# A change to a kernel

A Trainium2 kernel in Tile. Each change is traced through the code before it is run; then its result is given, and at the end why.

## The inputs

From the reference program:

~~~python
D_MODEL = 1024
BATCH = 1
SEQ = 1024
DEPTH = 1
HEAD_DIM = 64
ATTN_GROUPS = ((128, 1), (512, 4), (2048, 16))
ATTN_HEADS_PER_GROUP = 4
ATTN_HEADS = ATTN_HEADS_PER_GROUP * len(ATTN_GROUPS)
ATTN_WIDTH = ATTN_HEADS * HEAD_DIM
BAND_BLOCK = 128
RET_HEADS = 6
RET_QK_DIM = 64
RET_V_DIM = 128
RET_QK_WIDTH = RET_HEADS * RET_QK_DIM
RET_V_WIDTH = RET_HEADS * RET_V_DIM
RET_CHUNK = 128
MEM_LEN = 256
MEM_HEADS = 4
MEM_HEAD_DIM = 128
MEM_WIDTH = MEM_HEADS * MEM_HEAD_DIM
N_BRANCHES = 3
IN_WIDTH = 3 * ATTN_WIDTH + 2 * RET_QK_WIDTH + 2 * RET_V_WIDTH + MEM_WIDTH
D_FF = 2816
CONV_WIDTH = 3
ROPE_THETA = 10000.0
EPS = 1e-6
NEG_INF = -1e30
kernel_name = 'hybrid_dilated_retention_memory_encoder'
_first_inputs = setup_inputs
_narrow_inputs = setup_inputs
~~~

The reference program's inputs, by name, type and shape:

~~~text
x: float32 [1, 1024, 1024]
mem: float32 [1, 256, 1024]
g_mix: float32 [1, 1024]
w_in: float32 [1, 1024, 5120]
w_mem_kv: float32 [1, 1024, 1024]
g_mem: float32 [1, 1024]
ret_decay_fwd: float32 [1, 6]
ret_decay_bwd: float32 [1, 6]
g_ret: float32 [1, 768]
w_proj_attn: float32 [1, 768, 1024]
w_proj_ret: float32 [1, 768, 1024]
w_proj_mem: float32 [1, 512, 1024]
w_gate: float32 [1, 1024, 3072]
b_gate: float32 [1, 3072]
w_out: float32 [1, 1024, 1024]
g_ffn: float32 [1, 1024]
w_up: float32 [1, 1024, 5632]
conv_w: float32 [1, 3, 5632]
conv_b: float32 [1, 5632]
w_down: float32 [1, 2816, 1024]
g_final: float32 [1024]
~~~

## The kernel

This version passes the check below. Parts that the changes do not touch are left out, as marked.

~~~python
from contextlib import ExitStack
import numpy as np
import concourse.bass as bass
import concourse.tile as tile
from concourse import mybir
from concourse.masks import make_identity
from concourse._compat import with_exitstack
F32 = mybir.dt.float32
F32R = mybir.dt.float32r
AF = mybir.ActivationFunctionType
ALU = mybir.AluOpType
AX = mybir.AxisListType
P = 128
D = 1024
S = 1024
KT = D // P
NT = S // P
MEM = 256
DFF = 2816
NEG = -1e30
EPS = 1e-6
AH_W = 768
# ... lines 23 to 28 stand in the diff
    inv = f32(10000.0) ** (-(np.arange(0, 64, 2, dtype=f32) / f32(64)))
    ang = np.arange(S, dtype=f32)[:, None] * inv[None, :].astype(f32)
    cos, sin = np.cos(ang).T.astype(f32), np.sin(ang).T.astype(f32)
    cosT = np.tile(cos, (4, 1))
    sinT = np.concatenate([-sin, sin, -sin, sin], 0)
    i = np.arange(P)[:, None]
    j = np.arange(2 * P)[None, :]
# ... lines 36 to 55 left out
def merge(a, b):
    out, i, j = [], 0, 0
    while i < len(a) or j < len(b):
        if j >= len(b) or (i < len(a) and i * len(b) <= j * len(a)):
            out.append(a[i])
            i += 1
        else:
            out.append(b[j])
            j += 1
    return out
def run(steps):
    for s in steps:
        s()
def tile_chunks(w, blocks):
    return np.stack([
        w[r0:r0 + nr, c0:c0 + n].reshape(nr // P, P, n).transpose(1, 0, 2).reshape(P, -1)
        for r0, nr, c0, n in blocks
    ])
def mixer_blocks():
    r = []
    qkv = lambda j: [("i", 0, D, OFF_QR + P * j, P), ("i", 0, D, OFF_KR + P * j, P),
# ... lines 77 to 89 stand in the diff
    for g in range(DFF // 256 + 1):
        if g < DFF // 256:
            for b in (2 * g, 2 * g + 1):
                r += [("u", 0, D, b * P, P), ("u", 0, D, DFF + b * P, P)]
        if g > 0:
            r += [("d", 256 * (g - 1), 256, 0, 512), ("d", 256 * (g - 1), 256, 512, 512)]
    return r
def col_blocks(w, c0, n):
    return tile_chunks(w, [(0, w.shape[0], c0 + P * i, P) for i in range(n)])
def lay_out(i):
    w_in, kv, up, down = (i[n][0] for n in ("w_in", "w_mem_kv", "w_up", "w_down"))
    pick = {"i": w_in, "m": kv, "u": up, "d": down}
    cols = lambda v: np.asarray(v).reshape(-1, P).T
    f, b = i["ret_decay_fwd"][0], i["ret_decay_bwd"][0]
    top = np.arange(P)[:, None] < 64
    vec = [cols(i["g_mix"]), cols(i["g_mem"]), cols(i["g_ret"]), cols(i["b_gate"]), cols(i["g_ffn"]),
# ... lines 106 to 122 left out
def encoder_block(ctx: ExitStack, tc: tile.TileContext, x, mem, vec, w_mix, w_gate, w_pa, w_pr, w_pm,
                  w_out, w_mlp, g_final, t_rope, t_mask, t_ret, t_zeta, out):
    nc = tc.nc
    PS = bass.MemoryType.PSUM
    out = out[0]
    def pool(name, **kw):
        kw.setdefault("bufs", 1)
        return tc.tile_pool(name=name, reuse_waits="tile", **kw)
    cst = ctx.enter_context(tc.tile_pool(name="cst", bufs=1))
    dram = ctx.enter_context(tc.tile_pool(name="dram", bufs=1, space=bass.MemoryType.DRAM))
    ident = cst.tile([P, P], F32, name="ident")
    make_identity(nc, ident)
    vt = cst.tile([P, 248], F32, name="vec")
    gmix, gmem, gret, bgate, gffn = vt[:, 0:8], vt[:, 8:16], vt[:, 16:22], vt[:, 22:46], vt[:, 46:54]
    cw = [vt[:, 54 + 44 * i:98 + 44 * i] for i in range(3)]
    cb = vt[:, 186:230]
    nhalf = cst.tile([P, 16], F32, name="nhalf")
# ... lines 140 to 145 stand in the diff
        nc.tensor.matmul(o, lh, rl, start=False, stop=False, **kw)
        nc.tensor.matmul(o, ll, rh, start=False, stop=last, **kw)
    def hilo(hi, lo, src):
        nc.scalar.copy(hi, src)
        nc.vector.tensor_sub(lo, src, hi.bitcast(F32))
    class WStream:
        def __init__(self, wp, specs, ahead=2, raw_bufs=3, bufs=3):
            self.wp, self.specs, self.raw_bufs, self.bufs = wp, specs, raw_bufs, bufs
            self.raw, self.done = [], []
            self.i, self.ahead = 0, ahead
        def _load(self):
            src, a, b = self.specs[len(self.raw)]
            t = self.wp.tile([P, a, b], F32, name="wraw", tag="wraw", bufs=self.raw_bufs)
            nc.sync.dma_start(t, src)
            self.raw.append(t)
        def _prep(self):
# ... lines 162 to 164 left out
            _, a, b = self.specs[i]
            h = self.wp.tile([P, a, b], F32R, name="wh", tag="wh", bufs=self.bufs)
            l = self.wp.tile([P, a, b], F32R, name="wl", tag="wl", bufs=self.bufs)
# ... lines 168 to 170 left out
        def preload(self, n):
            while len(self.raw) < n:
                self._load()
        def get(self):
            i = self.i
            self.i += 1
            while len(self.raw) < min(i + 1 + self.ahead, len(self.specs)):
                self._load()
            while len(self.done) < min(i + 2, len(self.specs)):
                self._prep()
            r = self.done[i]
            self.done[i] = None
            return r
    def chunk_spec(w, i, kt):
        return (w[i].rearrange("p (k c) -> p k c", k=kt), kt, w.shape[2] // kt)
    def rstd_of(pl, ssq, n, scale, bufs=2):
        r = pl.tile([P, n], F32, name="rstd", tag="rstd", bufs=bufs)
# ... lines 188 to 204 stand in the diff
    specs = [chunk_spec(w_mix, i, nr // P) for i, (_, _, nr, _, _) in enumerate(mixer_blocks())]
    order = [(1, w_pr, 6), (0, w_pa, 6), (2, w_pm, 4)]
    for bi, wp_, kt in order:
        gt = [chunk_spec(w_gate, bi * KT + c, KT) for c in range(KT)]
        pr = [chunk_spec(wp_, c, kt) for c in range(KT)]
# ... lines 210 to 216 stand in the diff
    rn = ExitStack()
    n_p = rn.enter_context(pool("n_p", side="right"))
    nTh = [n_p.tile([P, S], F32R, name=f"nTh{k}", tag="n", bufs=16) for k in range(KT)]
    nTl = [n_p.tile([P, S], F32R, name=f"nTl{k}", tag="n", bufs=16) for k in range(KT)]
    pm = ExitStack()
    psA = pm.enter_context(pool("psA", space=PS))
    def acc():
        return psA.tile([P, HALF], F32, name="acc", tag="acc", bufs=3)
    psb = {}
    def small_ps(tag):
        return lambda: psb["pool"].tile([P, HALF], F32, name="ps" + tag, tag=tag, bufs=psb["bufs"][tag])
    pss, pst, psu, psy = (small_ps(t) for t in "stuy")
    def attn_psum(st, name, **bufs):
        psb["pool"] = st.enter_context(pool("ps_" + name, space=PS))
        psb["bufs"] = bufs
    pairs = PAIRS
    com = pm.enter_context(pool("com"))
    rope = com.tile([P, 2, S], F32, name="rope")
# ... lines 235 to 262 stand in the diff
        return com.tile([P, 18], F32, name=nm)
    na, zz, acc_ = (sm18(f"ls{i}") for i in range(3))
    ee, z2 = na, na
    nc.vector.tensor_scalar(na, lg, -1.0, None, op0=ALU.mult)
    nc.vector.tensor_tensor(na, na, lg, op=ALU.min)
    nc.scalar.activation(ee, na, AF.Exp)
# ... lines 269 to 274 left out
        nc.vector.tensor_mul(acc_, acc_, z2)
        nc.vector.tensor_scalar(acc_, acc_, 1.0 / m, None, op0=ALU.add)
    nc.vector.tensor_mul(acc_, acc_, zz)
    nc.vector.tensor_scalar(lg, lg, 0.0, None, op0=ALU.min)
    nc.vector.scalar_tensor_tensor(lg, acc_, -2.0, lg, op0=ALU.mult, op1=ALU.add)
    nc.vector.tensor_mul(zeta, zeta, lg[:, 0:12])
# ... lines 281 to 302 stand in the diff
        return t.rearrange("p (r l) -> p r l", r=dil)[:, :, h * n:(h + 1) * n]
    def perm_in(t, dil):
        return t.rearrange("p (l r) -> p r l", r=dil)
    def rotary(dst, dil=1, scale=None):
        def ev(ps, h):
            c = slice(h * HALF, (h + 1) * HALF)
            sw = com.tile([P, HALF], F32, name="sw", tag="sw", bufs=2)
            t = com.tile([P, HALF], F32, name="rt", tag="rt", bufs=1)
            for q in range(4):
                o = q ^ 1
                nc.scalar.copy(sw[q * 32:(q + 1) * 32], ps[o * 32:(o + 1) * 32])
            if scale is None:
                nc.vector.tensor_mul(t, ps, rope[:, 0, c])
                nc.vector.tensor_mul(sw, sw, rope[:, 1, c])
            else:
                nc.vector.scalar_tensor_tensor(t, ps, scale, rope[:, 0, c], op0=ALU.mult, op1=ALU.mult)
                nc.vector.scalar_tensor_tensor(sw, sw, scale, rope[:, 1, c], op0=ALU.mult, op1=ALU.mult)
            nc.vector.tensor_add(perm_out(dst, dil, h), perm_in(t, dil), perm_in(sw, dil))
        return ev
    def copy_T(dst, dil=1):
        def ev(ps, h):
            nc.scalar.copy(perm_out(dst, dil, h), perm_in(ps, dil))
        return ev
    def split_T(hi, lo):
        def ev(ps, h):
            c = slice(h * HALF, (h + 1) * HALF)
            hilo(hi[:, c], lo[:, c], ps)
# ... lines 330 to 342 stand in the diff
                box["w"] = (W.get(), W.get())
            ps = acc()
            for i in range(2):
                t = 2 * t2 + i
                for k in range(KT):
                    wh, wl = box["w"][k // 4]
                    mm3(ps[:, i * 256:(i + 1) * 256], nTh[k][:, t * P:(t + 1) * P], nTl[k][:, t * P:(t + 1) * P],
                        wh[:, k % 4], wl[:, k % 4], k == 0, k == KT - 1)
# ... lines 351 to 357 stand in the diff
            def ev(ps, h):
                if st["g"] is None:
                    st["g"] = st["pool"].tile([P, 2, S], F32, name="g", tag="g", bufs=1)
                nc.scalar.copy(st["g"][:, i, h * HALF:(h + 1) * HALF], ps)
            return ev
        return proj_T(gev(0)) + proj_T(gev(1))
    def attn_ret(j, st, bp):
        loc = {}
        def decays():
            dt = loc["dt"] = bp.tile([P, 2, P], F32, name="dt", tag="dt")
            xi = loc["xi"] = bp.tile([P, 2, 2, P], F32, name="xi", tag="xi")
            for i in range(2):
                h = 2 * j + i
                nc.vector.tensor_scalar(dt[:, i], rett[:, 1], lg[:, 6 + h:7 + h], None, op0=ALU.mult)
                nc.vector.scalar_tensor_tensor(dt[:, i], rett[:, 0], lg[:, h:h + 1], dt[:, i],
# ... lines 373 to 377 left out
            loc["st"] = [bp.tile([P, NT, P], F32, name="stt", tag="st", bufs=2) for _ in range(2)]
# ... lines 379 to 397 left out
        def kv(i, b):
            s_ = loc["st"][i]
# ... lines 400 to 413 left out
        def scan(i):
            s_ = loc["st"][i]
# ... lines 416 to 428 left out
        def chunk(i, b):
# ... lines 430 to 435 left out
            pr = bp.tile([P, 4, P], F32, name="pr", tag="pr", bufs=2)
# ... lines 437 to 455 left out
        def finish(b, i):
            yn = loc["yn"]
            h = 2 * j + i
            pt = pst()
# ... lines 460 to 470 left out
        steps = [decays, lambda: knat(0), lambda: knat(1)]
# ... lines 472 to 477 left out
    DIL = (1, 4, 16)
    def dense_attn(g, s, st):
        st["q"], st["k"] = qk_tile("q"), qk_tile("k")
        st["v"] = com.tile([P, S], F32, name="va", tag="v", bufs=2)
        return (proj_T(rotary(st["q"], DIL[g])) + proj_T(rotary(st["k"], DIL[g]))
                + proj_T(copy_T(st["v"], DIL[g])))
# ... lines 484 to 495 left out
    def attn_dil(g, s, st, ap_, stats):
        loc = {}
# ... lines 498 to 500 left out
        dil = DIL[g]
        def begin():
            loc["V"] = ap_.tile([P, 11, P], F32, name="V", tag="V")
            loc["U"] = ap_.tile([P, S], F32, name="U", tag="U", bufs=4)
# ... lines 505 to 513 left out
        def tile_s(u_):
# ... lines 515 to 521 left out
            for a in range(2):
                q0, k0, _, _ = til[2 * tp + a]
                nc.tensor.matmul(ps[:, a * w:(a + 1) * w], st["q"][r, q0:q0 + P], st["k"][r, k0:k0 + w],
                                 start=True, stop=True)
            for a in range(2):
# ... lines 527 to 529 left out
                nc.vector.tensor_tensor_reduce(out=sm[:, a], in0=ps[:, a * w:(a + 1) * w], in1=mk, scale=-0.125,
                                               scalar=3e38, op0=ALU.add, op1=ALU.min,
                                               accum_out=nm[:, i, t:t + 1])
            for a in range(2):
                t = 2 * tp + a
                nc.scalar.activation(sm[:, a], sm[:, a], AF.Exp, bias=nm[:, i, t:t + 1], scale=-1.0,
                                     accum_out=l[:, i, t:t + 1])
# ... lines 537 to 541 left out
        def tile_o(u_):
# ... lines 543 to 550 left out
            pt = ap_.tile([P, nk, 2, P], F32, name="pt_s", tag="pt_s", bufs=2)
# ... lines 552 to 568 left out
        def tail():
            stats[g] = (loc["U"], loc["nm"], loc["l"])
# ... lines 571 to 575 left out
        steps = [begin] + [lambda b=b: vnat(b) for b in range((len(starts) + 3) // 4)]
        steps += [lambda t=t: second(t) for t in range(-2, 8)] + [tail]
        return steps
    def unperm(dst, u, dil, b):
        nr = dil // 2
        o = dst.rearrange("p (l r) -> p r l", r=dil)[:, b * nr:(b + 1) * nr, :]
        nc.scalar.copy(o, u.rearrange("p (r l) -> p r l", r=nr))
# ... lines 583 to 594 stand in the diff
            for b in range(2):
                W2 = ap_.tile([P, 4, 2, 64], F32, name="lw", tag="sm", bufs=3)
                nc.vector.tensor_copy(W2, loc["lse"][:, g, :, 4 * b:4 * b + 4].rearrange("p h t -> p t h")
                                      [:, :, :, None].to_broadcast([P, 4, 2, 64]))
                ps = pst()
                for a in range(4):
                    t = 4 * b + a
                    nc.tensor.transpose(ps[:, a * P:(a + 1) * P],
                                        W2[:, a].rearrange("p a b -> p (a b)"), ident)
                if DIL[g] == 1:
                    nc.scalar.copy(L[:, b * HALF:(b + 1) * HALF], ps)
                else:
                    unperm(L, ps, DIL[g], b)
            loc["L"].append(L)
        def comb(h):
            c = slice(h * HALF, (h + 1) * HALF)
            L = [t[:, c] for t in loc["L"]]
            m = ap_.tile([P, HALF], F32, name="cm", tag="sm", bufs=3)
            z = ap_.tile([P, HALF], F32, name="cz", tag="sm", bufs=3)
            nc.vector.tensor_tensor(m, L[0], L[1], op=ALU.max)
            nc.vector.tensor_tensor(m, m, L[2], op=ALU.max)
            for g in range(3):
                nc.vector.tensor_sub(L[g], L[g], m)
                nc.scalar.activation(L[g], L[g], AF.Exp)
            nc.vector.tensor_add(z, L[0], L[1])
# ... lines 620 to 675 stand in the diff
            for a in range(2):
                c = slice((2 * b + a) * P, (2 * b + a + 1) * P)
                mm3(pv[:, a], qh[:, c], ql[:, c], kh[:, h], kl[:, h], True, True)
            ml_ = cp.tile([P, 4], F32, name="mxl", tag="mxl", bufs=3)
            mx, l = ml_[:, 0:2], ml_[:, 2:4]
            pr = cp.tile([P, 2, MEM], F32, name="pm", tag="pm", bufs=3)
            nc.vector.tensor_reduce(mx, pv, axis=AX.X, op=ALU.max)
            nc.vector.tensor_scalar(mx, mx, -sc, None, op0=ALU.mult)
            for a in range(2):
                nc.scalar.activation(pr[:, a], pv[:, a], AF.Exp, bias=mx[:, a:a + 1], scale=sc,
                                     accum_out=l[:, a:a + 1])
            nc.vector.reciprocal(l, l)
            for a in range(2):
                nc.vector.tensor_scalar(pr[:, a], pr[:, a], l[:, a:a + 1], None, op0=ALU.mult)
            loc[b] = pr
        def tile_o(b):
            pr = loc.pop(b)
            ps = pst()
            pv = ps.rearrange("p (k t q) -> p k t q", k=2, t=2)
            for a in range(2):
                for k in range(2):
                    nc.tensor.transpose(pv[:, k, a], pr[:, a, k * P:(k + 1) * P], ident)
            ph = cp.tile([P, 2, 2 * P], F32R, name="pth", tag="pth", bufs=2)
            pl = cp.tile([P, 2, 2 * P], F32R, name="ptl", tag="ptl", bufs=2)
            hilo(ph.rearrange("p k c -> p (k c)"), pl.rearrange("p k c -> p (k c)"), ps)
            if b % 2 == 0:
                loc["u"] = psu()
            u = loc["u"]
            c = slice((b % 2) * 256, (b % 2 + 1) * 256)
            d = slice(h * P, (h + 1) * P)
# ... lines 706 to 757 stand in the diff
                box["w"] = W.get()
            wh, wl = box["w"]
            ps = alloc()
# ... lines 761 to 789 stand in the diff
    def accg():
        return psG.tile([P, HALF], F32, name="accg", tag="accg", bufs=8)
    mg_p = ctx.enter_context(pool("mg"))
# ... lines 793 to 798 stand in the diff
        wh, wl = w
        kt = wh.shape[1]
        ps = accg()
        c = slice(h * HALF, (h + 1) * HALF)
        for k in range(kt):
            mm3(ps, wh[:, k], wl[:, k], rh[k][:, c], rl[k][:, c], k == 0, k == kt - 1)
# ... lines 805 to 818 stand in the diff
            yl.append(b)
# ... lines 820 to 831 stand in the diff
            w = W.get()
            sg = sgs.pop((bi, c))
            for h in range(2):
                ps = gemm(w, yh, yl, h)
                cs = slice(h * HALF, (h + 1) * HALF)
                m = mg[c][:, cs]
                if bi == order[0][0]:
                    nc.vector.tensor_mul(m, ps, sg[h])
                else:
                    nc.vector.tensor_mul(sg[h], ps, sg[h])
# ... lines 842 to 851 stand in the diff
    n2_p = ctx.enter_context(pool("n2_p"))
    n2h = [n2_p.tile([P, S], F32R, name=f"n2h{k}", tag="n2", bufs=16) for k in range(KT)]
    n2l = [n2_p.tile([P, S], F32R, name=f"n2l{k}", tag="n2", bufs=16) for k in range(KT)]
    h_p = po.enter_context(pool("h_p"))
    ssq = h_p.tile([P, NT, 4], F32, name="ssq")
    h_t = [mg_p.tile([P, D], F32, name=f"h{t}", tag="mg", bufs=8) for t in range(NT)]
    def pto():
        return psO.tile([P, HALF], F32, name="pto", tag="pto", bufs=2)
    for t in range(NT):
        nc.sync.dma_start(h_t[t], x[t * P:(t + 1) * P, :])
    for c in range(4):
        ws = (W.get(), W.get())
        rs = []
        tiles = {}
        def out_part(t, ks):
            if t not in tiles:
                tiles[t] = psO.tile([P, 256], F32, name="pso", tag="pso", bufs=6)
            for k in ks:
                wh, wl = ws[k // 4]
                mm3(tiles[t], mgh[k][:, t * P:(t + 1) * P], mgl[k][:, t * P:(t + 1) * P], wh[:, k % 4], wl[:, k % 4],
                    k == 0, k == KT - 1)
        for t in range(NT):
            if c == 0 and t % 4 == 0:
                for u in range(t, t + 4):
                    out_part(u, range(KT - 2))
            out_part(t, range(KT - 2, KT) if c == 0 else range(KT))
            ps = tiles.pop(t)
            hc = h_t[t][:, 256 * c:256 * (c + 1)]
            nc.vector.tensor_add(hc, hc, ps)
            junk = h_p.tile([P, 256], mybir.dt.bfloat16, name="junk", tag="junk", bufs=2)
            nc.scalar.activation(junk, hc, AF.Square, accum_out=ssq[:, t, c:c + 1])
# ... lines 883 to 900 stand in the diff
    psF = ctx.enter_context(pool("psF", space=PS))
    f_p = ctx.enter_context(pool("f_p", side="right"))
# ... lines 903 to 916 stand in the diff
                                       op0=ALU.mult, op1=ALU.add)
# ... lines 918 to 930 stand in the diff
            hilo(gh, gl, bb)
            r.append((gh, gl))
        return r
    def mlp_down(g, last):
        ws = (W.get(), W.get())
        for t in range(NT):
            pd = psF.tile([P, S], F32, name="psdl", tag="psup", bufs=3) if last else None
            if last:
                o = f_p.tile([P, D], F32, name="o", tag="cv", bufs=4)
                ssq = f_p.tile([P, 2], F32, name="ssq", tag="ssq", bufs=2)
            for h in range(2):
                wh, wl = ws[h]
                c = slice(h * HALF, (h + 1) * HALF)
                ps = pd[:, c] if last else psF.tile([P, HALF], F32, name="psd", tag="psd", bufs=2)
# ... lines 945 to 969 left out
def kernel(**inputs):
# ... lines 971 to 977 left out
    for name, a in lay_out({n: _np.asarray(v) for n, v in inputs.items()}).items():
        arrays[f"in_{name}_dram"] = a
        args.append(nc.dram_tensor(f"in_{name}_dram", a.shape, _mybir.dt.from_np(a.dtype), kind="ExternalInput").ap())
    for i, (shape, dtype) in enumerate(_OUTS):
        dt = _mybir.dt.from_np(_np.dtype(dtype))
        args.append(nc.dram_tensor(f"out_{i}_dram", shape, dt, kind="ExternalOutput").ap())
# ... lines 984 to 988 left out
~~~

## The check

Each version is built for the chip and then run in the instruction-level simulator with its race detector on. The run must end, and the outputs must be finite and agree with the reference within bounds. A version can fail by a data race, a semaphore race, a deadlock, NaN or inf, wrong values, a read of memory that it has not written, or a refusal by the build. The simulator fills memory that was never written with NaN and refuses most reads of bytes that still belong to an earlier tile. Tile gives a tile its slot at its first write; tiles of one tag take their slots in the order in which the code first writes them, while other ready work may be reordered; a deadlock over slots is found when the kernel is built.

## Change 1, to the kernel above

~~~diff
--- before.py
+++ after.py
@@ -23,6 +23,8 @@
 OFF_QA, OFF_KA, OFF_VA = 0, 768, 1536
 OFF_QR, OFF_KR, OFF_VR, OFF_GR, OFF_QM = 2304, 2688, 3072, 3840, 4608
 HALF = 512
+GA = 3
+GR = (3, 5, 7)
 PAIRS = [(g, s) for s in range(2) for g in range(3)]
 def shape_tables():
     f32 = np.float32
@@ -77,13 +79,12 @@
                      ("i", 0, 512, OFF_VR + 256 * j, 256), ("i", 512, 512, OFF_VR + 256 * j, 256)]
     gate = lambda j: [("i", 0, D, OFF_GR + 256 * j + P * i, P) for i in range(2)]
     dil = lambda g, s: [("i", 0, D, o + 256 * g + P * s, P) for o in (OFF_QA, OFF_KA, OFF_VA)]
+    r += [("m", 0, D, P * h, P) for h in range(4)]
+    r += [("m", 256 * q, 256, 512, 512) for q in range(4)]
+    r += [("i", 0, D, OFF_QM + P * h, P) for h in range(4)]
     r += qkv(0) + qkv(1) + gate(0) + qkv(2) + gate(1) + dil(*PAIRS[0]) + gate(2)
     for g, s in PAIRS[1:]:
         r += dil(g, s)
-    r += [("i", 0, D, OFF_QM + P * h, P) for h in range(2)]
-    r += [("m", 0, D, P * h, P) for h in range(4)]
-    r += [("m", 256 * q, 256, 512, 512) for q in range(4)]
-    r += [("i", 0, D, OFF_QM + P * h, P) for h in range(2, 4)]
     return r
 def mlp_blocks():
     r = []
@@ -140,6 +141,7 @@
     nc.gpsimd.memset(nhalf, -0.5)
     yr_d = dram.tile([768, S], F32, name="yr_d")
     ya_d = dram.tile([768, S], F32, name="ya_d")
+    ym_d = dram.tile([512, S], F32, name="ym_d")
     def mm3(o, lh, ll, rh, rl, first, last, skip=False):
         kw = dict(skip_group_check=True) if skip else {}
         nc.tensor.matmul(o, lh, rh, start=first, stop=False, **kw)
@@ -188,17 +190,20 @@
         nc.vector.tensor_scalar(r, ssq, scale, EPS, op0=ALU.mult, op1=ALU.add)
         nc.gpsimd.tensor_tensor(r, r, nhalf[:, :n], op=ALU.pow)
         return r
-    def norm_rows(pl, xt, xs):
+    def diag_of(pl, r, bufs):
+        dg = pl.tile([P, P], F32, name="dg", tag="dg", bufs=bufs)
+        nc.vector.tensor_scalar(dg, ident, r[:, 0:1], None, op0=ALU.mult)
+        return dg
+    def norm_diag(pl, xt, bufs):
         ssq = pl.tile([P, 1], F32, name="ssq", tag="ssq", bufs=2)
-        nc.scalar.activation(xs, xt, AF.Square, accum_out=ssq)
-        r = rstd_of(pl, ssq, 1, 1.0 / D)
-        nc.vector.tensor_scalar(xs, xt, r[:, 0:1], None, op0=ALU.mult)
-    def to_T(alloc, rows, gain, k, dsth, dstl, kr=None):
+        junk = pl.tile([P, D], mybir.dt.bfloat16, name="junk", tag="junk", bufs=1)
+        nc.scalar.activation(junk, xt, AF.Square, accum_out=ssq)
+        return diag_of(pl, rstd_of(pl, ssq, 1, 1.0 / D), bufs)
+    def to_T(alloc, rows, diags, gain, k, dsth, dstl):
         n = len(rows) * P
         pt = alloc()
-        kr = k if kr is None else kr
-        for i, r in enumerate(rows):
-            nc.tensor.transpose(pt[:, i * P:(i + 1) * P], r[:, kr * P:(kr + 1) * P], ident)
+        for i, (r, dg) in enumerate(zip(rows, diags)):
+            nc.tensor.matmul(pt[:, i * P:(i + 1) * P], r[:, k * P:(k + 1) * P], dg, start=True, stop=True)
         nc.scalar.activation(dsth, pt[:, :n], AF.Copy, scale=gain[:, k:k + 1])
         nc.vector.scalar_tensor_tensor(dstl, pt[:, :n], gain[:, k:k + 1], dsth.bitcast(F32),
                                        op0=ALU.mult, op1=ALU.subtract)
@@ -210,7 +215,7 @@
         if bi == 2:
             specs += gt + pr
         else:
-            specs += gt[:2] + [q for c in range(KT) for q in [pr[c]] + gt[c + 2:c + 3]]
+            specs += gt[:GA] + [q for c in range(KT) for q in [pr[c]] + gt[c + GA:c + GA + 1]]
     specs += [chunk_spec(w_out, i, 4) for i in range(8)]
     specs += [chunk_spec(w_mlp, i, nr // P) for i, (_, _, nr, _, _) in enumerate(mlp_blocks())]
     W = WStream(ctx.enter_context(pool("w_p")), specs)
@@ -235,28 +240,57 @@
     mask = com.tile([P, 7, P], F32, name="mask")
     rett = com.tile([P, 4, P], F32, name="rett")
     zeta = com.tile([P, 12], F32, name="zeta")
-    bp_s = ExitStack()
-    attn_psum(bp_s, "ret", s=2, t=1, u=1, y=1)
-    with pool("xin") as xp:
-        xt = [xp.tile([P, D], F32, name=f"x{t}", tag="x", bufs=8) for t in range(NT)]
-        xs = []
-        for t in range(NT):
-            nc.sync.dma_start(xt[t], x[t * P:(t + 1) * P, :])
-            if t == 0:
-                nc.sync.dma_start(vt, vec)
-            if t == 1 or t == 3:
-                W.preload((t + 1) // 2)
-        for d_, s_ in ((rope, t_rope), (rett, t_ret), (zeta, t_zeta), (mask, t_mask)):
-            nc.sync.dma_start(d_, s_)
-        for t in range(NT):
-            b = xp.tile([P, D], F32, name=f"xs{t}", tag="xs", bufs=4)
-            norm_rows(com, xt[t], b)
-            xs.append(b)
-            if t % 2 == 1:
-                c = slice((t - 1) * P, (t + 1) * P)
-                for k in range(KT):
-                    to_T((pst, pss, psu, pss, psy)[k % 5], xs, gmix, k, nTh[k][:, c], nTl[k][:, c])
-                xs = []
+    cm_s = ExitStack()
+    attn_psum(cm_s, "crs", s=2, t=2, u=1)
+    ck = cm_s.enter_context(pool("km"))
+    kmr = [ck.tile([P, 4, MEM], F32R, name="km" + t, tag="km" + t) for t in "hl"]
+    vmr = [ck.tile([P, 2, HALF], F32R, name="vm" + t, tag="vm" + t) for t in "hl"]
+    xs_ = ExitStack()
+    xp = xs_.enter_context(pool("xin"))
+    mt = [xp.tile([P, D], F32, name=f"mem{t}", tag="x", bufs=8) for t in range(MEM // P)]
+    xt = [xp.tile([P, D], F32, name=f"x{t}", tag="x", bufs=8) for t in range(NT)]
+    for t in range(2):
+        nc.sync.dma_start(mt[t], mem[t * P:(t + 1) * P, :])
+        if t == 0:
+            nc.sync.dma_start(vt, vec)
+    for t in range(NT):
+        if t < 6 and t % 2 == 0:
+            W.preload(t // 2 + 1)
+        nc.sync.dma_start(xt[t], x[t * P:(t + 1) * P, :])
+    for d_, s_ in ((rope, t_rope), (rett, t_ret), (zeta, t_zeta), (mask, t_mask)):
+        nc.sync.dma_start(d_, s_)
+    mh = xp.tile([P, KT, MEM], F32R, name="mh", tag="mh")
+    ml = xp.tile([P, KT, MEM], F32R, name="ml", tag="ml")
+    dg = [norm_diag(xp, m, 4) for m in mt]
+    for k in range(KT):
+        to_T((pst, pss, psu, pst, pss)[k % 5], mt, dg, gmem, k, mh[:, k], ml[:, k])
+    def km_part(h):
+        wh, wl = W.get()
+        ps = acc()
+        for k in range(KT):
+            mm3(ps[:, :MEM], wh[:, k], wl[:, k], mh[:, k], ml[:, k], k == 0, k == KT - 1)
+        hilo(kmr[0][:, h], kmr[1][:, h], ps[:, :MEM])
+    vps = []
+    def vm_part(q):
+        wh, wl = W.get()
+        if q == 0:
+            vps.extend([acc(), acc()])
+        for t in range(2):
+            for k in range(2):
+                kk = 2 * q + k
+                mm3(vps[t], mh[:, kk, t * P:(t + 1) * P], ml[:, kk, t * P:(t + 1) * P],
+                    wh[:, k], wl[:, k], kk == 0, kk == KT - 1)
+            if q == 3:
+                hilo(vmr[0][:, t], vmr[1][:, t], vps[t])
+    for t in range(0, NT, 2):
+        km_part(t // 2)
+        dg = [norm_diag(xp, a, 4) for a in xt[t:t + 2]]
+        c = slice(t * P, (t + 2) * P)
+        for k in range(KT):
+            to_T((pst, pss, psu, pst, pss)[k % 5], xt[t:t + 2], dg, gmix, k, nTh[k][:, c], nTl[k][:, c])
+    for q in range(4):
+        vm_part(q)
+    xs_.close()
     lg = com.tile([P, 18], F32, name="lg")
     nc.vector.tensor_copy(lg, vt[:, 230:248])
     def sm18(nm):
@@ -281,22 +315,18 @@
     nc.scalar.activation(zeta, zeta, AF.Exp)
     gcd = com.tile([P, 6], F32, name="gcd")
     nc.scalar.activation(gcd, lg[:, 12:18], AF.Exp, scale=float(P))
-    def proj_T(evac, parts=1):
+    def proj_T(evac):
         box = {}
-        def half(h, i, n):
-            if "w" not in box:
+        def half(h):
+            if h == 0:
                 box["w"] = W.get()
-            if i == 0:
-                box["ps"] = acc()
             wh, wl = box["w"]
-            ps = box["ps"]
-            w = HALF // n
-            c = slice(h * HALF + i * w, h * HALF + (i + 1) * w)
+            ps = acc()
+            c = slice(h * HALF, (h + 1) * HALF)
             for k in range(KT):
-                mm3(ps[:, i * w:(i + 1) * w], wh[:, k], wl[:, k], nTh[k][:, c], nTl[k][:, c], k == 0, k == KT - 1)
-            if i == n - 1:
-                evac(ps, h)
-        return [lambda i=i: half(0, i, parts) for i in range(parts)] + [lambda: half(1, 0, 1)]
+                mm3(ps, wh[:, k], wl[:, k], nTh[k][:, c], nTl[k][:, c], k == 0, k == KT - 1)
+            evac(ps, h)
+        return [lambda: half(0), lambda: half(1)]
     def perm_out(t, dil, h):
         L = S // dil
         n = HALF // dil
@@ -330,13 +360,13 @@
         return ev
     def qk_tile(tag, dt=F32):
         return com.tile([P, S], dt, name=tag, tag=tag, bufs=2)
-    def dense_ret(j, st):
+    def dense_ret_qk(j, st):
         st["q"], st["k"] = qk_tile("q"), qk_tile("k")
+        a, b = proj_T(rotary(st["q"])), proj_T(rotary(st["k"], scale=0.125))
+        return [q for p in zip(a, b) for q in p]
+    def dense_ret_v(j, st):
         st["v"] = [com.tile([P, NT, P], F32, name="v0", tag="v", bufs=2),
                    st["pool"].tile([P, NT, P], F32, name="v1", tag="v1", bufs=2)]
-        n = 2 if j == 0 else 1
-        a, b = proj_T(rotary(st["q"]), n), proj_T(rotary(st["k"], scale=0.125), n)
-        steps = [q for p in zip(a, b) for q in p]
         box = {}
         def vpart(t2):
             if t2 == 0:
@@ -351,7 +381,7 @@
             for i in range(2):
                 nc.scalar.copy(st["v"][i][:, 2 * t2:2 * t2 + 2, :],
                                ps.rearrange("p (a i b) -> p a i b", a=2, i=2)[:, :, i])
-        return steps + [lambda t2=t2: vpart(t2) for t2 in range(4)]
+        return [lambda t2=t2: vpart(t2) for t2 in range(4)]
     def dense_ret_gate(st):
         st["g"] = None
         def gev(i):
@@ -583,12 +613,13 @@
     def combine(s, stats, ap_):
         loc = {}
         def lse():
+            loc["st"] = dict(stats)
             loc["lse"] = ap_.tile([P, 3, 2, 8], F32, name="lse", tag="lse")
             for g in range(3):
-                nc.vector.tensor_copy(loc["lse"][:, g], stats[g][2])
+                nc.vector.tensor_copy(loc["lse"][:, g], loc["st"][g][2])
             nc.scalar.activation(loc["lse"], loc["lse"], AF.Ln)
             for g in range(3):
-                nc.vector.tensor_sub(loc["lse"][:, g], loc["lse"][:, g], stats[g][1])
+                nc.vector.tensor_sub(loc["lse"][:, g], loc["lse"][:, g], loc["st"][g][1])
             loc["L"] = []
         def bcast(g):
             L = ap_.tile([P, S], F32, name="L", tag="L", bufs=3)
@@ -620,56 +651,19 @@
             nc.vector.tensor_add(z, z, L[2])
             nc.vector.reciprocal(z, z)
             for g in range(3):
-                U = stats[g][0]
+                U = loc["st"][g][0]
                 nc.vector.tensor_mul(L[g], L[g], z)
                 nc.vector.tensor_mul(U[:, c], U[:, c], L[g])
         def store():
             for g in range(3):
                 k = 2 * g + s
-                nc.gpsimd.dma_start(ya_d[k * P:(k + 1) * P, :], stats[g][0])
+                nc.gpsimd.dma_start(ya_d[k * P:(k + 1) * P, :], loc["st"][g][0])
         return [lse] + [lambda g=g: bcast(g) for g in range(3)] + [lambda: comb(0), lambda: comb(1), store]
-    def mem_norm(ap_, st):
-        rows = []
-        for t in range(2):
-            a = ap_.tile([P, D], F32, name="ma", tag="L", bufs=3)
-            nc.sync.dma_start(a, mem[t * P:(t + 1) * P, :])
-            ssq = com.tile([P, 1], F32, name="ssq", tag="ssq", bufs=2)
-            junk = com.tile([P, D], mybir.dt.bfloat16, name="junk", tag="rt")
-            nc.scalar.activation(junk, a, AF.Square, accum_out=ssq)
-            r = rstd_of(com, ssq, 1, 1.0 / D)
-            nc.vector.tensor_scalar(a, a, r[:, 0:1], None, op0=ALU.mult)
-            rows.append(a)
-        st["mh"] = ap_.tile([P, KT, MEM], F32R, name="mh", tag="mh")
-        st["ml"] = ap_.tile([P, KT, MEM], F32R, name="ml", tag="ml")
-        for k in range(KT):
-            to_T(pst, rows, gmem, k, st["mh"][:, k], st["ml"][:, k])
-    def mem_kv(st):
-        def km(h):
-            if h == 0:
-                st["km"] = com.tile([P, 4, MEM], F32, name="km", tag="v", bufs=2)
-                st["vm"] = com.tile([P, 2, HALF], F32, name="vm", tag="v", bufs=2)
-            wh, wl = W.get()
-            ps = acc()
-            for k in range(KT):
-                mm3(ps[:, :MEM], wh[:, k], wl[:, k], st["mh"][:, k], st["ml"][:, k], k == 0, k == KT - 1)
-            nc.scalar.copy(st["km"][:, h], ps[:, :MEM])
-        def vm(q):
-            wh, wl = W.get()
-            if q == 0:
-                st["vps"] = [acc(), acc()]
-            for t in range(2):
-                for k in range(2):
-                    kk = 2 * q + k
-                    mm3(st["vps"][t], st["mh"][:, kk, t * P:(t + 1) * P], st["ml"][:, kk, t * P:(t + 1) * P],
-                        wh[:, k], wl[:, k], kk == 0, kk == KT - 1)
-                if q == 3:
-                    nc.scalar.copy(st["vm"][:, t], st["vps"][t])
-        return [lambda h=h: km(h) for h in range(4)], [lambda q=q: vm(q) for q in range(4)]
-    def attn_mem(h, st, cp, ym):
+    def attn_mem(h, qm, cp):
         loc = {}
         sc = float(P) ** -0.5
-        qh, ql = st["qm"][h]
-        (kh, kl), (vh, vl) = st["kmr"], st["vmr"]
+        qh, ql = qm
+        (kh, kl), (vh, vl) = kmr, vmr
         def tile_s(b):
             ps = pss()
             pv = ps.rearrange("p (t m) -> p t m", t=2)
@@ -706,52 +700,12 @@
             for k in range(2):
                 mm3(u[:, c], vh[:, k, d], vl[:, k, d], ph[:, k], pl[:, k], k == 0, k == 1)
             if b % 2 == 1:
-                nc.scalar.copy(ym[h][:, (b // 2) * HALF:(b // 2 + 1) * HALF], u)
+                o = cp.tile([P, HALF], F32, name="ymo", tag="ymo", bufs=2)
+                nc.scalar.copy(o, u)
+                nc.gpsimd.dma_start(ym_d[d, (b // 2) * HALF:(b // 2 + 1) * HALF], o)
         return ([lambda: tile_s(0), lambda: tile_s(1)]
                 + [lambda b=b: (tile_o(b), tile_s(b + 2) if b + 2 < 4 else None) for b in range(4)])
-    bp = bp_s.enter_context(pool("ret"))
-    rst = [{"pool": bp} for _ in range(3)]
-    ast = [dict() for _ in pairs]
-    run(dense_ret(0, rst[0]))
-    carry = []
-    for j in range(3):
-        de = dense_ret(j + 1, rst[j + 1]) if j < 2 else dense_attn(*pairs[0], ast[0])
-        de = de + dense_ret_gate(rst[j])
-        main, late = attn_ret(j, rst[j], bp)
-        run(merge(de, carry + main))
-        carry = late
-    run(carry)
-    bp_s.close()
-    ap_s = ExitStack()
-    attn_psum(ap_s, "dil", s=2, t=2, u=1)
-    ap_ = ap_s.enter_context(pool("dil"))
-    stats = {}
-    carry = []
-    cm_ = {}
-    for i, (g, s) in enumerate(pairs):
-        at = carry + attn_dil(g, s, ast[i], ap_, stats)
-        carry = []
-        if i + 1 < len(pairs):
-            de = dense_attn(*pairs[i + 1], ast[i + 1])
-            if i == 1:
-                de = de + [lambda: mem_norm(ap_, cm_)]
-        else:
-            cm_["qm"] = {h: (qk_tile("q", F32R), qk_tile("k", F32R)) for h in range(2)}
-            km_steps, vm_steps = mem_kv(cm_)
-            de = []
-            for h in range(2):
-                de += proj_T(split_T(*cm_["qm"][h]))
-            de += km_steps
-        run(merge(de, at))
-        if g == 2:
-            carry = combine(s, dict(stats), ap_)
-    run(merge(vm_steps, carry))
-    ap_s.close()
-    ym_s = ExitStack()
-    ym_p = ym_s.enter_context(pool("ym_p", side="right"))
-    ym = [ym_p.tile([P, S], F32, name=f"ym{h}", tag="ym", bufs=4) for h in range(4)]
-    sg_p = ym_s.enter_context(pool("sg_p", side="right"))
-    def gate_steps(bi, c, sgs, alloc, tiles=None):
+    def gate_steps(bi, c, sgs, alloc, tiles=None, act=AF.Sigmoid):
         box = {}
         def half(h):
             if h == 0:
@@ -761,29 +715,56 @@
             cs = slice(h * HALF, (h + 1) * HALF)
             for k in range(KT):
                 mm3(ps, wh[:, k], wl[:, k], nTh[k][:, cs], nTl[k][:, cs], k == 0, k == KT - 1)
-            sg = (sg_p.tile([P, HALF], F32, name="sg", tag="sg", bufs=4) if tiles is None
+            sg = (sg_p.tile([P, HALF], F32, name="sg", tag="sg", bufs=2 * GA) if tiles is None
                   else tiles[:, cs])
-            nc.scalar.activation(sg, ps, AF.Sigmoid, bias=bgate[:, bi * KT + c:bi * KT + c + 1])
+            nc.scalar.activation(sg, ps, act, bias=bgate[:, bi * KT + c:bi * KT + c + 1])
             sgs.setdefault((bi, c), []).append(sg)
         return [lambda: half(0), lambda: half(1)]
-    cp_s = ExitStack()
-    attn_psum(cp_s, "crs", s=2, t=2, u=1)
-    cp = cp_s.enter_context(pool("crs"))
-    for n, (a, b) in (("km", (4, MEM)), ("vm", (2, HALF))):
-        cm_[n + "r"] = [cp.tile([P, a, b], F32R, name=n + t, tag=n + t) for t in "hl"]
-        hilo(*cm_[n + "r"], cm_[n])
-    cm_["qm"][2] = [cp.tile([P, S], F32R, name="qm" + t, tag="qm" + t) for t in "hl"]
+    cp = cm_s.enter_context(pool("crs"))
+    qms = [(qk_tile("q", F32R), qk_tile("k", F32R)) if h < 2 else
+           [cp.tile([P, S], F32R, name="qm" + t, tag="qm" + t, bufs=2) for t in "hl"] for h in range(4)]
+    for h in range(2):
+        run(proj_T(split_T(*qms[h])))
+    rst = [dict() for _ in range(3)]
+    ast = [dict() for _ in pairs]
+    de = proj_T(split_T(*qms[2])) + proj_T(split_T(*qms[3])) + dense_ret_qk(0, rst[0])
+    at = [q for h in range(4) for q in attn_mem(h, qms[h], cp)]
+    run(merge(de, at))
+    cm_s.close()
+    bp_s = ExitStack()
+    attn_psum(bp_s, "ret", s=2, t=1, u=1, y=1)
+    bp = bp_s.enter_context(pool("ret"))
+    for r in rst:
+        r["pool"] = bp
+    run(dense_ret_v(0, rst[0]))
+    carry = []
+    for j in range(3):
+        de = (dense_ret_qk(j + 1, rst[j + 1]) + dense_ret_v(j + 1, rst[j + 1]) if j < 2
+              else dense_attn(*pairs[0], ast[0]))
+        de = de + dense_ret_gate(rst[j])
+        main, late = attn_ret(j, rst[j], bp)
+        run(merge(de, carry + main))
+        carry = late
+    run(carry)
+    bp_s.close()
     sgs = {}
-    for h in range(4):
-        if h == 0:
-            de = proj_T(split_T(*cm_["qm"][2]))
-        elif h == 1:
-            cm_["qm"][3] = (qk_tile("q", F32R), qk_tile("k", F32R))
-            de = proj_T(split_T(*cm_["qm"][3]))
+    sg_s = ExitStack()
+    sg_p = sg_s.enter_context(pool("sg_p", side="right"))
+    ap_s = ExitStack()
+    attn_psum(ap_s, "dil", s=2, t=2, u=1)
+    ap_ = ap_s.enter_context(pool("dil"))
+    stats = {}
+    carry = []
+    for i, (g, s) in enumerate(pairs):
+        at = carry + attn_dil(g, s, ast[i], ap_, stats)
+        carry = combine(s, stats, ap_) if g == 2 else []
+        if i + 1 < len(pairs):
+            de = dense_attn(*pairs[i + 1], ast[i + 1])
         else:
-            de = gate_steps(order[0][0], h - 2, sgs, acc)
-        run(merge(de, attn_mem(h, cm_, cp, ym)))
-    cp_s.close()
+            at += carry
+            de = [q for c in range(GA) for q in gate_steps(order[0][0], c, sgs, acc, act=AF.Identity)]
+        run(merge(de, at))
+    ap_s.close()
     pm.close()
     pg = ExitStack()
     psG = pg.enter_context(pool("psG", space=PS))
@@ -793,6 +774,10 @@
     mg = [mg_p.tile([P, S], F32, name=f"mg{c}", tag="mg", bufs=8) for c in range(KT)]
     gs = ExitStack()
     y_p = gs.enter_context(pool("y_p"))
+    gm_p = gs.enter_context(pool("gm_p"))
+    for ts in sgs.values():
+        for t in ts:
+            nc.scalar.activation(t, t, AF.Sigmoid)
     def y_tile(tag):
         return y_p.tile([P, S], F32R, name=tag, tag=tag, bufs=6)
     def gemm(w, rh, rl, h):
@@ -805,14 +790,11 @@
         return ps
     mgh = mgl = None
     for bi, _, kt in order:
-        yd = {0: ya_d, 1: yr_d, 2: None}[bi]
+        yd = {0: ya_d, 1: yr_d, 2: ym_d}[bi]
         yh, yl = [], []
         for k in range(kt):
-            if yd is not None:
-                r = W.wp.tile([P, S], F32, name="yraw", tag="wraw", bufs=3)
-                nc.sync.dma_start(r, yd[k * P:(k + 1) * P, :])
-            else:
-                r = ym[k]
+            r = W.wp.tile([P, S], F32, name="yraw", tag="wraw", bufs=3)
+            nc.sync.dma_start(r, yd[k * P:(k + 1) * P, :])
             a, b = y_tile("yh"), y_tile("yl")
             hilo(a, b, r)
             yh.append(a)
@@ -820,12 +802,12 @@
         if bi == 2:
             for c in range(KT):
                 t = (y_p.tile([P, S], F32, name="sgc", tag="yh" if c < 2 else "yl", bufs=6) if c < 4
-                     else ym_p.tile([P, S], F32, name="sgc", tag="ym", bufs=4))
+                     else gm_p.tile([P, S], F32, name="sgc", tag="gm", bufs=4))
                 run(gate_steps(bi, c, sgs, accg, t))
             mgh = [n_p.tile([P, S], F32R, name=f"mgh{k}", tag="n", bufs=16) for k in range(KT)]
             mgl = [n_p.tile([P, S], F32R, name=f"mgl{k}", tag="n", bufs=16) for k in range(KT)]
         else:
-            for c in range(2):
+            for c in range(GA):
                 if (bi, c) not in sgs:
                     run(gate_steps(bi, c, sgs, accg))
         for c in range(KT):
@@ -842,10 +824,10 @@
                     nc.vector.tensor_add(m, m, sg[h])
                 if bi == 2:
                     hilo(mgh[c][:, cs], mgl[c][:, cs], m)
-            if bi != 2 and c + 2 < KT:
-                run(gate_steps(bi, c + 2, sgs, accg))
+            if bi != 2 and c + GA < KT:
+                run(gate_steps(bi, c + GA, sgs, accg))
     gs.close()
-    ym_s.close()
+    sg_s.close()
     pg.close()
     po = ExitStack()
     psO = po.enter_context(pool("psO", space=PS))
@@ -883,18 +865,11 @@
             if c == 3:
                 r = h_p.tile([P, 1], F32, name="hss", tag="hss", bufs=2)
                 nc.vector.tensor_reduce(r, ssq[:, t], axis=AX.X, op=ALU.add)
-                rs.append(rstd_of(h_p, r, 1, 1.0 / D, bufs=5))
-                if t % 2 == 1:
-                    s_ = slice((t - 1) * P, (t + 1) * P)
-                    for q in range(2):
-                        rows = []
-                        for i in range(2):
-                            b = h_p.tile([P, HALF], F32, name="hs", tag="hs", bufs=4)
-                            nc.vector.tensor_scalar(b, h_t[t - 1 + i][:, q * HALF:(q + 1) * HALF], rs[i][:, 0:1],
-                                                    None, op0=ALU.mult)
-                            rows.append(b)
-                        for k in range(4 * q, 4 * q + 4):
-                            to_T(pto, rows, gffn, k, n2h[k][:, s_], n2l[k][:, s_], k - 4 * q)
+                rs.append(diag_of(h_p, rstd_of(h_p, r, 1, 1.0 / D), 5))
+                if t in GR:
+                    s_ = slice((t + 1 - len(rs)) * P, (t + 1) * P)
+                    for k in range(KT):
+                        to_T(pto, h_t[t + 1 - len(rs):t + 1], rs, gffn, k, n2h[k][:, s_], n2l[k][:, s_])
                     rs = []
     rn.close()
     po.close()
@@ -903,14 +878,12 @@
     NB = DFF // P
     gfin = f_p.tile([P, D], F32, name="gfin")
     nc.gpsimd.dma_start(gfin, bass.AP(tensor=g_final.tensor, offset=g_final.offset, ap=[[0, P], [1, D]]))
-    def up_conv(col):
-        w = W.get()
+    def up_half(ps, w, h):
         wh, wl = w
-        ps = psF.tile([P, S], F32, name="psup", tag="psup", bufs=3)
-        for h in range(2):
-            c = slice(h * HALF, (h + 1) * HALF)
-            for k in range(KT):
-                mm3(ps[:, c], wh[:, k], wl[:, k], n2h[k][:, c], n2l[k][:, c], k == 0, k == KT - 1)
+        c = slice(h * HALF, (h + 1) * HALF)
+        for k in range(KT):
+            mm3(ps[:, c], wh[:, k], wl[:, k], n2h[k][:, c], n2l[k][:, c], k == 0, k == KT - 1)
+    def conv(col, ps):
         t = f_p.tile([P, S], F32, name="cv", tag="cv", bufs=4)
         nc.scalar.activation(t, ps, AF.Identity, bias=cb[:, col:col + 1], scale=cw[1][:, col:col + 1])
         nc.vector.scalar_tensor_tensor(t[:, 1:S], ps[:, 0:S - 1], cw[0][:, col:col + 1], t[:, 1:S],
@@ -918,13 +891,35 @@
         nc.vector.scalar_tensor_tensor(t[:, 0:S - 1], ps[:, 1:S], cw[2][:, col:col + 1], t[:, 0:S - 1],
                                        op0=ALU.mult, op1=ALU.add)
         return t
+    def up_pair(b):
+        cols = (b, NB + b)
+        pss_, ws = [], []
+        def start(i):
+            ws.append(W.get())
+            pss_.append(psF.tile([P, S], F32, name="psup", tag="psup", bufs=3))
+        if b == 0:
+            for h in range(2):
+                for i in range(2):
+                    if h == 0:
+                        start(i)
+                    up_half(pss_[i], ws[i], h)
+            return [conv(cols[i], pss_[i]) for i in range(2)]
+        r = []
+        for i in range(2):
+            start(i)
+            for h in range(2):
+                up_half(pss_[i], ws[i], h)
+            r.append(conv(cols[i], pss_[i]))
+            if i == 0:
+                nc.scalar.activation(r[0], r[0], AF.Silu)
+        return r
     def mlp_up(gI):
         r = []
         for i in range(2):
             b = 2 * gI + i
-            a = up_conv(b)
-            nc.scalar.activation(a, a, AF.Silu)
-            bb = up_conv(NB + b)
+            a, bb = up_pair(b)
+            if b == 0:
+                nc.scalar.activation(a, a, AF.Silu)
             nc.vector.tensor_mul(bb, a, bb)
             gh = f_p.tile([P, S], F32R, name="gh", tag="gh", bufs=4)
             gl = f_p.tile([P, S], F32R, name="gl", tag="gl", bufs=4)
~~~

### Trace

1. The hunks, in the diff's order.
 - Constants: `GA = 3` and `GR = (3, 5, 7)` are added.
 - `mixer_blocks`: the four K chunks, four V chunks and four memory-query chunks of the memory branch move to the front.
 - `ym_d`: a DRAM tile of 512 x 1024 for the memory branch.
 - `diag_of`, `norm_diag`, `to_T`: the transpose becomes a matmul against a diagonal of rstd.
 - Gate specs: the lookahead goes from 2 to `GA`.
 - Start: pools `km` and `xin` (tags x, mh, ml, junk, dg, ssq, rstd), with `km_part` and `vm_part`.
 - `proj_T` loses its parts; the retention projections split into `dense_ret_qk` and `dense_ret_v`.
 - `combine` snapshots `stats`; `mem_norm` and `mem_kv` go; `attn_mem` stores to `ym_d` through tag ymo.
 - The main sequence is reordered; `sg_p` gets 6 slots; `gm_p` is new.
 - The output stage groups tokens by `GR`; `up_pair` replaces `up_conv`.

2. Weight order. Do the `W.get()` calls meet their chunks? `km_part(t // 2)` takes 0..3, `vm_part` 4..7, `proj_T(split_T(...))` 8..11. In `dense_ret_qk(0)` the zipped steps take q and then k, and `dense_ret_v` takes two at `t2 == 0`. Later come qkv(1), gate(0), qkv(2), gate(1), dil, gate(2), in the list's order. Shapes: a V chunk is 256 rows x 512, so `wh[:, k]` has k = 0, 1 and width 512. The order agrees.

3. Gate specs. `gt[:3]`, then pr[0], gt[3], ..., pr[4], gt[7], pr[5..7]. The code pops `(bi, c)` after its `W.get()` and issues gate c+3 while `c + GA < KT`. For c = 0, 4 and 7 this gives gate 3, gate 7 and none. Six halves are live at most, and each pair is consumed before the next is written. The slot order closes.

4. Weight slots. Zipped q and k hold two wh tiles while `get` prepares a third; wh has three. The raw stream keeps one raw tile unprepared, leaving slots for yraw. No cycle shows here.

5. q/k slots in the memory phase. `de` has 8 steps and `at` has 4 * 6 = 24, so step i of `de` is emitted once j reaches 3i. The first write of rst[0]'s q is step 4, at j = 12, after heads 0 and 1 have all been emitted. qms[2] is complete at j = 3 and qms[3] at j = 9, before their readers at 12 and 18. The two slots of each tag suffice.

6. Diagonal matmul. `out = lhsT.T @ rhs` with lhsT a row block and rhs diag(r) gives out[c, t] = x[t, c] * r[t], a transposed and scaled block. Each column slice has its own start=True group that finishes before the next, so clearing the bank's bits spoils no partial sum. Operands are both F32 in SBUF, output in PSUM. For `GR`, t = 3 gives 4 rows and width 512, t = 5 and 7 give 2 rows; five dg slots hold four. Correct.

7. PSUM. acc 3 plus s 2, t 2, u 1 is 8 banks. `vps` holds two acc banks across `vm_part`, after the `km_part` copies. That fits.

8. `combine`. For i = 2 it is built before `tail` runs, but `loc["st"] = dict(stats)` executes as the first `at` step of the next merge, before the next `tail`. The last one is appended after `attn_dil`. The snapshot holds the right three groups. U has four slots and the old ones are stored before more are needed.

9. `ym_d` has every row written (`d` covers 128 rows per head, both halves) and is a Tile DRAM tile like `ya_d`, so the load waits for the store. The pending Identity gates receive Sigmoid in place before use.

10. SBUF at the start. Outer pools:
 - cst: 512 + 992 + 64 = 1568.
 - w_p: 9 * 4096 = 36864.
 - n_p: 16 * 4096 = 65536.
 - com: rope 8192, mask 3584, rett 2048, q/k/v 24576, sw 4096, rt 2048, small tiles about 360, together about 44904.

 Sum 148872. New: km 4 * 4096 = 16384. xin: x 8 * 4096 = 32768, mh and ml 16384, junk 2048, dg 2048, small 16, together 53264. Total 218520. The Trainium skill's SBUF page puts usable space at about 208 KiB per partition (224 less 16 of DMA scratch), 212992 bytes. This is 5528 over, if com's later tags are reserved while xin is open.

11. Could com's q, k and v be placed lazily, rescuing that phase? Test on a phase without com: the gated merge, after `pm.close()`. Live: cst 1568, w_p 36864, n_p 65536, mg 32768, y_p 12 * 4096 = 49152, gm_p 4 * 4096 = 16384, sg_p 6 * 2048 = 12288. Total 214560, which is 1568 over. The old version had ym 16384 and sg 8192 there: 210464, which fits. The rise is exactly the two extra sg slots from `bufs=2 * GA`.

12. Is the limit really near there? The old memory-attention phase is a cross-check, leaving out the ssq and rstd that the old com also held: 148872 + ym 16384 + sg 8192 + km/vm 16384 + qm 8192 + pm 6144 + pth/ptl 8192 + mxl 48 = 212408, just 584 below 212992. It passed with com counted whole, so the accounting is consistent with the limit, though it does not prove it.

13. Other phases. New crs: 148872 + 16384 + qm 16384 + pm 6144 + pth/ptl 8192 + ymo 4096, about 200 thousand. The output stage drops hs (8192) for dg (2560). `up_pair` uses the same three psup tiles and four cv tiles, and `conv` reads finished halves. None of these adds a fault.

14. Weighing: order, numerics and synchronisation close on the printed lines. Space does not: the start phase exceeds 208 KiB by about 5.4 KiB, and the merge phase exceeds it by 1.5 KiB on simultaneous pools alone. The forecast is a build refusal for lack of SBUF, met before any simulation; the doubt is the exact usable limit and how the builder lays out pools.

Verdict before the run: the build refuses it (chance of passing: 24 in 100).

### Result

The version was refused by the build.

~~~text
ValueError: Not enough space for pool "xin" with 52.125 kb per partition, max_allocated=0 in MemoryType.SB. There was 46.34375 kb per partition left
  Pool allocated at kernel.py:249
  line 980, in kernel: encoder_block(tc, *args)
~~~

## Trying a fix

Steps 10 and 11 found both overflows. The message's 52.125 kb for `xin` is step 10's total, rounded up; 46.34375 kb remain. Two fewer `x` slots save 8 kb, provided late loads move. `gm_p` needs one slot fewer; `sg_p` can hold the last gate.

~~~diff
--- before.py
+++ after.py
@@ -248,6 +248,6 @@
     xs_ = ExitStack()
     xp = xs_.enter_context(pool("xin"))
-    mt = [xp.tile([P, D], F32, name=f"mem{t}", tag="x", bufs=8) for t in range(MEM // P)]
-    xt = [xp.tile([P, D], F32, name=f"x{t}", tag="x", bufs=8) for t in range(NT)]
+    mt = [xp.tile([P, D], F32, name=f"mem{t}", tag="x", bufs=6) for t in range(MEM // P)]
+    xt = [xp.tile([P, D], F32, name=f"x{t}", tag="x", bufs=6) for t in range(NT)]
     for t in range(2):
         nc.sync.dma_start(mt[t], mem[t * P:(t + 1) * P, :])
@@ -257,5 +257,6 @@
         if t < 6 and t % 2 == 0:
             W.preload(t // 2 + 1)
-        nc.sync.dma_start(xt[t], x[t * P:(t + 1) * P, :])
+        if t < 4:
+            nc.sync.dma_start(xt[t], x[t * P:(t + 1) * P, :])
     for d_, s_ in ((rope, t_rope), (rett, t_ret), (zeta, t_zeta), (mask, t_mask)):
         nc.sync.dma_start(d_, s_)
@@ -284,4 +285,6 @@
                 hilo(vmr[0][:, t], vmr[1][:, t], vps[t])
     for t in range(0, NT, 2):
+        for u in range(t + 4, min(t + 6, NT)):
+            nc.sync.dma_start(xt[u], x[u * P:(u + 1) * P, :])
         km_part(t // 2)
         dg = [norm_diag(xp, a, 4) for a in xt[t:t + 2]]
@@ -803,5 +806,5 @@
             for c in range(KT):
                 t = (y_p.tile([P, S], F32, name="sgc", tag="yh" if c < 2 else "yl", bufs=6) if c < 4
-                     else gm_p.tile([P, S], F32, name="sgc", tag="gm", bufs=4))
+                     else gm_p.tile([P, S], F32, name="sgc", tag="gm", bufs=3) if c < 7 else None)
                 run(gate_steps(bi, c, sgs, accg, t))
             mgh = [n_p.tile([P, S], F32R, name=f"mgh{k}", tag="n", bufs=16) for k in range(KT)]
~~~

`xin` falls to 44.125 kb, below 46.34375. Each late row load now follows the reads that free its slot. The merge phase falls to 210464 bytes, the old version's total; gate 7 takes two `sg` slots whose earlier gates are already consumed. The `dil` pool beside `sg_p` should fit, since 16 kb of `mh` and `ml` left it. The remaining risk is a synchronisation or value fault that no run has yet reached. Chance of passing: 80 in 100.

The patched version passed the check.

The run confirms that the two space cuts together pass the check; it was not run on a chip. The patch cures the fault for the check and gives up two row loads issued ahead. "step 10's total, rounded up" is false: step 10 has 53264 bytes, the pool 53376, and padding makes the difference. Nor does "provided late loads move" follow: x6 and x7 already reused slots. Neither that move nor the `gm_p` hunk was tested alone.

## Why change 1 failed

A pool's whole size, every tag times its slots with small tiles padded, must fit in the space left when it is placed; the refusal sets `xin`'s 52.125 kb against the 46.34375 kb left. Before the change, eight x and four xs slots, 49152 bytes, stood without km beneath them. The second rule is step 11's: pools open together share one budget. Before the change four ym and four sg slots kept the merge phase at 210464 bytes.

On a chip. The build refuses this version, so no program exists and nothing reaches a chip.

The trace in hindsight. The forecast was right. Step 10 decided it, naming xin on top of the outer pools and km. Step 10 is false in "small 16, together 53264": ssq and rstd, two slots each, take 128 with padding; its "5528 over" is 5920 by the message, and step 14's "about 5.4 KiB" is 5.78. Step 12 makes the same slip: mxl is 16 bytes in three slots, 96 with padding and not 48, so its 212408 is 212456 and its 584 is 536 by that count. Step 10's com small tiles were an estimate; the outer sum was 280 bytes low if the limit is 212992. The result answers step 11's opening question in the negative: com's tags gave no room back when xin was placed. The merge overflow of step 11 was never reached by a run; the patched version does not have it.

To carry over. When phases are reordered so that new SBUF pools open beside long-lived ones, or when an SBUF pool's tiles or slots grow, add up each SBUF tag's largest tile, rounded up to a multiple of 32 bytes, times its slots, at each pool opening, and do it again for each later phase whose set of open pools, tile sizes or slot counts changed.
